# A change to a kernel

A Trainium2 kernel in raw Bass. Each change is traced through the code before it is run; then its result is given, and at the end why.

## The inputs

From the reference program:

~~~python
D_MODEL = 1024
BATCH = 1
SEQ = 256
DEPTH = 2
EPS = 1e-6
D_FF = -(-8 * D_MODEL // (3 * 256)) * 256
POOL_WINDOWS = (2, 4, 8, 16)
POOL_WIDTH = D_MODEL // 2
POOL_GROUP = POOL_WIDTH // len(POOL_WINDOWS)
HGRN_HEADS = 4
HGRN_DK = 128
HGRN_DV = (D_MODEL // 2) // HGRN_HEADS
HGRN_CHUNK = 64
HGRN_KW = HGRN_HEADS * HGRN_DK
HGRN_VW = HGRN_HEADS * HGRN_DV
HYB_IN = POOL_WIDTH + 2 * HGRN_KW + 2 * HGRN_VW
HYB_OUT = POOL_WIDTH + HGRN_VW
DIL_GROUPS = ((128, 1), (512, 4), (2048, 16))
ATT_HEADS_PER_GROUP = 8
ATT_HEAD_DIM = 64
ATT_GROUP_WIDTH = ATT_HEADS_PER_GROUP * ATT_HEAD_DIM
N_ATT_HEADS = len(DIL_GROUPS) * ATT_HEADS_PER_GROUP
ATT_QKV = 3 * len(DIL_GROUPS) * ATT_GROUP_WIDTH
ATT_OUT = ATT_GROUP_WIDTH
REL_BUCKETS = 32
REL_MAX_DIST = 2048
N_HYB = (DEPTH + 1) // 2
N_ATT = DEPTH // 2
D_MIX = D_MODEL
FOX_HEADS = 8
FOX_HEAD_DIM = 64
FOX_WIDTH = FOX_HEADS * FOX_HEAD_DIM
Q_BLOCK = 128
S5_WIDTH = D_MIX - FOX_WIDTH
S5_GROUP = 16
S5_STATE = 64
def setup_inputs(seed=0):
    out = dict(first_inputs(seed))
    for name, value in second_inputs(seed + 1).items():
        if name != "x":
            out[name + "_2"] = value
    return out
def setup_inputs(seed=0):
    import zlib
    import numpy as np
    out = dict(_drawn_inputs(seed))
    spreads = {}
    factors = {'s5_a_re_2': 64.0,
     's5_a_im_2': 33.464,
     's5_log_dt_2': 41.136,
     's5_b_re_2': 40.496,
     's5_b_im_2': 38.424,
     's5_c_re_2': 51.176,
     's5_c_im_2': 43.112,
     's5_b_glu_2': 52.529,
     'mlstm_conv_b_2': 27.375,
     'mlstm_i_bias_2': 36.987,
     'moe_b_group_2': 22.079,
     'moe_b_expert_2': 26.955}
    for name, (base, spread) in spreads.items():
        noise = np.random.default_rng([zlib.crc32(name.encode()), seed]).standard_normal(out[name].shape)
        drawn = base * np.exp(spread * noise) if base else spread * noise
        out[name] = jnp.asarray(drawn.astype(out[name].dtype))
    for name, factor in factors.items():
        out[name] = (out[name] * factor).astype(out[name].dtype)
    return out
~~~

## The kernel

This version passes the check below. Parts that the changes do not touch are left out, as marked.

~~~python
import math
from contextlib import ExitStack
import numpy as np
import concourse.bass as bass
from concourse import mybir
ALU = mybir.AluOpType
ACTF = mybir.ActivationFunctionType
F32 = mybir.dt.float32
F32R = mybir.dt.float32r
I32 = mybir.dt.int32
AX = mybir.AxisListType
P = 128
S = 256
# ... lines 14 to 22 left out
ARENA = 16128
# ... lines 24 to 29 left out
PARAM_COLS = [
    ("c", 8), ("npre", 32), ("adab", 96), ("pscale", 4), ("lbl", 4), ("onorm", 1),
# ... lines 32 to 35 left out
CONST_COLS = [("ident", 128), ("onesd", 128), ("causal", 128), ("hm", 896), ("hsel", 16), ("tt", 256),
# ... lines 37 to 39 left out
    out, at = {}, 0
# ... lines 41 to 46 left out
CO, CN = offsets(CONST_COLS)
AO, AN = offsets(AUX_COLS)
def weight_plan():
# ... lines 50 to 55 left out
        for at, count in ranges:
# ... lines 57 to 70 left out
    for l in range(2):
# ... lines 72 to 75 left out
        else:
# ... lines 77 to 80 left out
            def values(half):
                for g in range(3):
                    k("att_w_qkv", (0,), 3072 + g * 512 + half * 256)
            narrow(0)
            values(0)
            narrow(1)
            narrow(2)
            values(1)
            narrow(3)
            rows("att_w_out", 4)
        first["ffn", l] = len(out)
# ... lines 92 to 94 left out
    for l in range(2):
# ... lines 96 to 99 left out
        else:
            for kind, pair in MLS_ORDER:
                cols("odd_w_in_2", (1024 * "qkvo".index(kind) + pair * 256, 1))
            rows("odd_w_out_2", 8)
        first["moe", l] = len(out)
        for i in range(NJOB * 4 + 1):
            if i < NJOB * 4:
                for part in range(4):
                    out.append(("moe_w_gate_up", "m", (l, i // 4, i % 4), 0, part))
# ... lines 109 to 114 left out
PLAN, FIRST = weight_plan()
# ... lines 116 to 125 left out
    11: (("v", 3, 0), ("v", 3, 1)), 12: (("o", 2, 0),), 13: (("o", 2, 1),), 14: (("o", 3, 0),), 15: (("o", 3, 1),),
}
MLS_SILUS = {2: 1, 5: 2, 10: 3}
WIDE_FFN = (("ffn", 0),)
# ... lines 130 to 135 stand in the diff
    at = 1
    for p in range(2, 12):
        n, part = ADA_PARTS[p]
        if p == 5:
# ... lines 140 to 145 stand in the diff
            if 8 * p + k not in ADA_BEHIND_LEVELS:
                step.setdefault(pieces[k], []).append(8 * p + k)
# ... lines 148 to 155 stand in the diff
ADA_STEP, ADA_TOTAL, ADA_END = ada_plan()
ADA_FIRST = (0, 1, 12, 2, 3, 4, 13, 5, 6, 7, 14, 8, 9, 15, 10, 11)
ADA_BY_PE = (12, 13, 14, 15)
def ada_count(x):
    return x + 1 - sum(1 for y in ADA_BY_PE if y <= x)
def ada_places():
    piece = {x: n for n, xs in ADA_STEP.items() for x in xs}
    piece.update((x, 22) for x in ADA_BEHIND_LEVELS)
    place, count, before, load = [], [], [], {}
    times, last = {}, {}
    for x in range(96):
# ... lines 167 to 178 left out
        times[i] = times.get(i, 0) + 1
        place.append(i)
        count.append(times[i])
        before.append(last.get(i))
        if x >= 20:
            early = piece[x] - (9 if 24 <= x < 28 else 3 if 28 <= x < 32 else 8 if 32 <= x < 40 else 6)
            if 22 <= i < 28:
                early = max(early, FIRST["ffn", 0])
            load.setdefault(max(early, piece.get(before[x], 0)), []).append(x)
        last[i] = x
    return place, count, before, load
ADA_PLACE, ADA_COUNT, ADA_BEFORE, ADA_LOAD = ada_places()
def raw_plan():
    place, count, before = [], [], []
    last, times, near, far = {}, {}, 0, 0
    for n, (_, kind, _, _, _) in enumerate(PLAN):
# ... lines 195 to 201 left out
        times[x] = times.get(x, 0) + 1
        count.append(times[x])
        before.append(last.get(x))
        last[x] = n
# ... lines 206 to 210 left out
class Own:
    def __init__(self, e, sig):
        self.e, self.sig, self.last = e, sig, None
    def __call__(self, ins, sig=None):
# ... lines 215 to 217 left out
        self.last = (sig.sem, sig.n)
        return self.last
    def frees(self, ins, u):
        sem, n = u.free
        ins.then_inc(sem, 1)
        self.last = (sem, n)
        return self.last
    def wait(self, at=None):
        sem, n = at or self.last
# ... lines 227 to 229 left out
        self.b, self.fill, self.free, self.before, self.piece = b, fill, free, before, piece
class Ring:
    def __init__(self, base, fill, free):
        self.base, self.fill, self.free = base, fill, free
        size = len(fill)
        self.i, self.filled, self.freed, self.prior, self.uses = 0, [0] * size, [0] * size, [None] * size, {}
    def take(self, tag, piece, k=1, fill=None, free=None):
# ... lines 237 to 239 left out
        before = []
# ... lines 241 to 243 left out
        last = b + k - 1
        if fill is None:
            self.filled[last] += 1
            fill = (self.fill[last], self.filled[last])
        if free is None:
            self.freed[last] += 1
            free = (self.free[last], self.freed[last])
        u = Use(self.base + b, fill, free, before, piece)
# ... lines 252 to 254 left out
        self.uses[tag] = u
# ... lines 256 to 266 left out
        self.t, self.at, self.end = t, at, end
    def take(self, n):
        at = self.at
# ... lines 270 to 272 left out
def build(nc, a, out):
    ctx = ExitStack()
    with ctx:
# ... lines 276 to 285 left out
        PSA = ctx.enter_context(nc.psum_tensor("PSA", [P, 2048], F32))
        PSB = ctx.enter_context(nc.psum_tensor("PSB", [P, 2048], F32))
        XT = sb("XT", 2048)
        XHL = sb("XHL", 4096, F32R)
        GHF = plain("GHF", 2048)
        GH = sb("GH", 2048, F32R)
        GLF = plain("GLF", 2048)
        GL = sb("GL", 2048, F32R)
        ACC = sb("ACC", 1024)
        AD = sb("AD", 2048)
# ... lines 296 to 304 left out
        AR = sb("AR", ARENA)
        MC = sb("MC", 168)
        SM = sb("SM", 800)
        CT = sb("CT", CN)
# ... lines 309 to 319 left out
        s_sq, s_t2, s_xl, s_diag, s_mu = (sig(f"s_{n}_made") for n in ("sq", "t2", "xl", "diag", "mu"))
        s_xn, s_v, s_y, s_upd, s_fin = (sig(f"s_{n}_made") for n in ("xn", "v", "y", "upd", "fin"))
        s_gh, s_gl = sig("s_gh_made"), sig("s_gl_made")
        ring = Ring(0, [sig(f"s_bank{i}_filled").sem for i in range(4)], [sig(f"s_bank{i}_free").sem for i in range(4)])
# ... lines 324 to 330 stand in the diff
            return PR[0:p, at + a0:at + a0 + n]
        def cst(name, a0=0, n=None, p=P):
            at, w = CO[name]
            n = w - a0 if n is None else n
            return CT[0:p, at + a0:at + a0 + n]
        ident, onesd = cst("ident"), cst("onesd")
# ... lines 337 to 340 left out
        junk, diag = T2[:, :], v3(T2[:, 1792:2048], 2)
# ... lines 342 to 344 left out
        st_post, st_pre, st_ln = (MC[:, 96 + 24 * i:120 + 24 * i] for i in range(3))
        def bank(b, lo=0, hi=512, p=P, p0=0):
            t = PSA if b < 4 else PSB
            o = (b % 4) * 512
            return t[p0:p0 + p, o + lo:o + hi]
        def quarter(t, b):
            return t[:, 512 * b:512 * b + 512]
# ... lines 352 to 355 left out
        def row_of(i, k):
            return ident[0:k, i:i + 1].to_broadcast([k, P])
# ... lines 358 to 364 left out
        ends = sorted(list(FIRST.values())[1:] + [len(PLAN)])
# ... lines 366 to 370 left out
        GLB, at = {}, 0
        for name, n in (("hyb", 3), (("ffn", 0), NF), ("att", 2), (("ffn", 1), NF), ("fox", 4), (("moe", 0), NTURN),
# ... lines 373 to 378 left out
        r = Region(AR, 0, ARENA)
# ... lines 380 to 386 left out
        poolw = v3(T2[:, 0:512], 4)
        ada_at = [AD[:, 1024 * i:1024 * i + 1024] for i in range(2)]
        ada_at += [AR[:, x:x + 1024] for x in range(2048, 15360, 1024)] + [T1[:, 0:1024]]
        ada_at += [YH, AR[:, 13824:14848]]
# ... lines 391 to 397 stand in the diff
        r = Region(AR, 0, ARENA)
        btab = r.take(6144)
        aqf, akf = v3(r.take(3072), 12), v3(r.take(3072), 12)
        avt = v3(r.take(3072), 2)
        apts = [T2[:, 768:1536], r.take(768)]
        aSb = [T1[:, 0:768], T1[:, 768:1536], T2[:, 0:768]]
        aot = GHF[:, 1024:2048]
        r = Region(AR, 0, ARENA)
        YS, fqf, fuf = (v3(r.take(1024), 4) for _ in range(3))
        glu = [T2[:, 1024:1536], T2[:, 1536:2048], RS[:, 512:1024], ACC[:, 512:1024]]
        fkf, fvt = v3(r.take(1024), 4), v3(r.take(1024), 2)
        fcf, fcw = r.take(256)[0:8, :], r.take(256)[0:8, :]
        fot = AR[:, r.at + 256:r.at + 1280]
        fSb, fpts = [r.take(256) for _ in range(3)], [r.take(256) for _ in range(2)]
        fpr = v3(AR[:, r.at:r.at + 1024], 4)
# ... lines 413 to 417 left out
        r = Region(AR, 15312, ARENA)
        foxg, mlsg = v3(r.take(64), 8), r.take(128)
        blk, cblk = AR[:, 1024:2048], AR[:, 2048:3072]
        An_n = v3(AR[:, 3072:3584], 4)
# ... lines 422 to 425 left out
        sHr, Nn = v3(RS[:, 0:512], 4), v3(ACC[:, 0:512], 4)
# ... lines 427 to 430 left out
        fq_at, fk_at = (tuple(v3(x[:, 1024 * y:1024 * y + 1024], 4) for y in range(2)) for x in (GHF, GLF))
        r = Region(AR, 0, ARENA)
# ... lines 433 to 445 left out
        etmp = [AR[:, 15504 + 256 * x:15760 + 256 * x] for x in range(2)]
        ediag = v3(etmp[0], 2)
        r = Region(AR, r.at, 15376)
# ... lines 449 to 497 left out
        s_sil, s_acc, s_eout, s_xp = (sig(f"s_{n}_made") for n in ("sil", "acc", "eout", "xp"))
# ... lines 499 to 505 left out
        def _(e):
            taken = [0]
            def mm(o, l, r, start, stop, skip=False):
                return e.matmul(o, l, r, start=start, stop=stop, skip_group_check=skip)
# ... lines 510 to 513 left out
            def use(tag, k=1, of=ring, fill=None, free=None):
                u = of.take(tag, taken[0] - 1, k, fill, free)
                for sem, n in u.before:
                    e.wait_ge(sem, n)
                return u
            def busy(count, b=None):
                prior = ring.prior[ring.i]
# ... lines 521 to 539 stand in the diff
                    ada_total(ADA_TOTAL[n])
                taken[0] += 1
                e.wait_ge(s_lo.sem, n + 1)
                return n, hi_slot(n), lo_slot(n)
            def half_of_features(u, half, stage):
# ... lines 545 to 560 left out
            def wide_half(u, half, stage):
                n, h, l = piece()
                h, l = v3(h, 4), v3(l, 4)
                for f in range(2):
                    large_and_small = v3(bank(u.b + f), 2)
                    for k in range(4):
# ... lines 567 to 569 left out
                        mm(large_and_small, h[:, k, f * P:(f + 1) * P], xhl[:, :, kk, :], half == k == 0, kk == 7, skip=True)
                        t = mm(large_and_small[:, 1, :], l[:, k, f * P:(f + 1) * P], xh[:, kk, :], False, kk == 7, skip=True)
# ... lines 572 to 602 left out
            def down(i, made, first, last, bank_of=lambda b: 4 + b):
                n, h, l = piece()
                e.wait_ge(s_gl.sem, made)
                for b in range(4):
                    ts, fs = slice(b // 2 * P, b // 2 * P + P), slice(b % 2 * 512, b % 2 * 512 + 512)
                    t = mm3(bank(bank_of(b)), gh[:, i, ts], gl[:, i, ts], h[:, fs], l[:, fs], first, last)
                    if last:
                        t.then_inc(s_y.sem, 1)
                if not last:
                    t.then_inc(s_used.sem, 1)
            def down_by_tiles(rows, made, last, bank_of=lambda b: 4 + b, first=False, between=None):
                ps = []
                for m in range(2):
# ... lines 616 to 618 left out
                    for x, i in enumerate(rows):
                        end = last and x == len(rows) - 1
                        if m == 0:
                            ps.append(piece())
                            e.wait_ge(s_gl.sem, made[x])
                        n, h, l = ps[x]
# ... lines 625 to 632 left out
            def into_features(stage, src, by, ready, each=1):
                st = STAGE[stage]
                for j in range(8):
# ... lines 636 to 640 left out
                    for m in range(2):
                        to, part = bank(u.b, o + m * P, o + m * P + P), src[:, m * 1024 + j * P:m * 1024 + j * P + P]
                        t = e.transpose(to, part, ident) if by is None else mm(to, part, by[m], True, True)
                    if j % each == each - 1:
                        t.then_inc(u.fill[0], 1)
            def into_features_by_tiles(st, by, ready, between):
                us = [use(("tp", st, j), free=(s_t2.sem, 8 * st + j + 2)) for j in range(0, 8, 2)]
                for m in range(2):
                    e.wait_ge(*ready[m])
                    for j in range(8):
                        o, at = j % 2 * 256 + m * P, m * 1024 + j * P
                        to, part = bank(us[j // 2].b, o, o + P), XT[:, at:at + P]
                        t = e.transpose(to, part, ident) if by is None else mm(to, part, by[:, m, :], True, True)
                        if m and j % 2:
                            t.then_inc(us[j // 2].fill[0], 1)
                    if m == 0:
                        for _ in range(between):
                            mm(bank(4, 0, 256), ident, cst("hm", 0, 256), True, True)
            def pre(n):
# ... lines 660 to 666 stand in the diff
                    e.wait_ge(sem, n)
            def layer_norm(k):
                st = STAGE[STAGES[5 + k]]
                for m in range(2):
# ... lines 671 to 680 left out
                    if m == 0:
                        e.wait_ge(s_ta.sem, 8 * k + 4)
                        for _ in range(4):
                            mm(bank(5, 0, 256), ident, cst("hm", 0, 256), True, True)
            def layer_norm_and_logits(k):
                l = k // 2
                st = STAGE["moe", l]
                wr = v3(par("wr", l * 160, 160), 8)
                for m in range(2):
# ... lines 690 to 699 left out
                    if m == 0:
                        e.wait_ge(s_ta.sem, 8 * k + 1)
                        for _ in range(4):
                            mm(bank(5, 0, 256), ident, cst("hm", 0, 256), True, True)
# ... lines 704 to 710 left out
            def turn(i, src, n, made):
                u = use(("pt", i), 1 if n <= 4 else 2, of=pring)
                e.wait_ge(*made)
                for x in range(n):
                    t = e.transpose(bank(u.b + x // 4, (x % 4) * P, (x % 4) * P + P), src[:, x * P:(x + 1) * P], ident)
                t.then_inc(u.fill[0], 1)
            def turn_out(stage, src, tiles):
                us = [use((stage, "tf", f), free=(s_gl.sem, GLB[stage] + f // 2 + 1)) for f in range(0, 4, 2)]
                for m in range(2):
                    e.wait_ge(s_ot.sem, tiles + m + 1)
                    for f in range(4):
                        u = us[f // 2]
                        t = e.transpose(bank(u.b, f % 2 * 256 + m * P, f % 2 * 256 + m * P + P),
                                        src[:, m * 512 + f * P:m * 512 + (f + 1) * P], ident)
# ... lines 725 to 728 left out
            busy(14)
            shifts = use(("ada", 1), of=pring)
            e.wait_ge(s_csil.sem, 1)
            for x in ADA_BY_PE:
                if x == ADA_BY_PE[2]:
                    pre(0)
                if x == ADA_BY_PE[3]:
                    ada_total(0)
                e.wait_ge(s_ada[ADA_PLACE[x]].sem, 16 * ADA_COUNT[x])
                for f in range(8):
                    mm(bank(shifts.b, f, f + 1), ada_at[ADA_PLACE[x]][:, f * P:(f + 1) * P], csil[:, x - 8:x - 7],
# ... lines 740 to 746 stand in the diff
                features(("u", s), "hyb")
            for s in range(2):
                features(("q", s), "hyb")
            for s in range(2):
# ... lines 751 to 760 left out
            def level(li):
                e.wait_ge(s_lev.sem, li + 1)
                for half in range(2):
                    u = use(("lev", li, half), of=pring if li % 2 else ring)
# ... lines 765 to 783 left out
            busy(7)
# ... lines 785 to 791 left out
            e.wait_ge(*pring.uses["lev", 7, 1].free)
# ... lines 793 to 800 left out
            e.wait_ge(*gring.uses["ada", 3].free)
# ... lines 802 to 843 left out
            gated(("ffn", 0), NF, bias_rows)
# ... lines 845 to 850 left out
            def att_scores(i):
# ... lines 852 to 858 left out
                for g in (0, 2, 1) if qt else (0, 1, 2):
                    tile, o = g * 4 + h // 2, (h + g // 2) % 2 * 64
                    t = mm(PSA[:, at + g * n:at + g * n + n],
                           aqf[o:o + 64, tile, qt * P:qt * P + P], akf[o:o + 64, tile, 0:n], True, True, skip=True)
                t.then_inc(u.fill[0], 1)
            def att_value(i):
# ... lines 865 to 868 left out
                e.wait_ge(*pring.uses["pt", i].free)
# ... lines 870 to 882 left out
            def turn_heads(g):
                if g:
                    e.wait_ge(s_gl.sem, GLB["att"] + 1)
                for m in range(2):
                    e.wait_ge(s_ot.sem, 2 * g + m + 1 if g else 2)
                    for f in range(2):
                        at = m * 512 + (2 * g + f) * P
                        t = e.transpose(bank(4, f * 256 + m * P, f * 256 + m * P + P), aot[:, at:at + P], ident)
# ... lines 891 to 907 left out
            for i in range(16):
# ... lines 909 to 911 left out
                for x in ATT_BESIDE.get(i, ()):
# ... lines 913 to 926 left out
            def s5_blocks(at):
                for k, (where, src) in enumerate(((12, cblk), (18, blk), (21, blk2))):
                    if at == where:
                        e.wait_ge(s_s5b.sem, 1 + k)
                        for r in range(2):
                            u = use(("s5t", k, r))
                            for i in range(4):
                                t = e.transpose(bank(u.b, i * P, i * P + P), v4(src, 2, 4)[:, r, i, :], ident)
                            t.then_inc(u.fill[0], 1)
                if at == 24:
                    u = use("s5db")
                    e.wait_ge(*ring.uses["s5t", 0, 1].free)
                    for i in range(4):
                        for r in range(2):
                            for jj in range(4):
                                c = r * 512 + i * P + 32 * jj
                                t = mm(bank(u.b, 32 * i, 32 * i + 32, p=32, p0=32 * jj), blk[:, c:c + 32],
                                       CTt[r][:, i, 32 * jj:32 * jj + 32], r == 0, r == 1, skip=True)
# ... lines 945 to 980 left out
            def fox_value(i):
                h, qt = divmod(i, 2)
                e.wait_ge(*pring.uses["pt", 16 + i].free)
# ... lines 984 to 1003 left out
            def fox_scores(i):
# ... lines 1005 to 1010 left out
                t = mm(bank(u.b, 0, n), fq_at[h % 2][:, h // 2, qt * P:qt * P + P], fk_at[h % 2][:, h // 2, 0:n],
                       False, True, skip=True)
# ... lines 1013 to 1078 left out
            def moe(l):
                stage = ("moe", l)
                def gate_and_up(u, i, part):
# ... lines 1082 to 1084 left out
                    if j in (0, NJOB - 1):
                        tile = j // (NJOB - 1)
                        jh, jl = (x[:, :, tile * P:tile * P + P] for x in (xh, xl))
                        if i % 4 == 0 and part % 2 == 0:
                            e.wait_ge(s_xlj.sem, 4 * l + 2 * tile + part // 2 + 1)
                    else:
                        jh, jl = emix[(j - 1) % 2]
                        if i % 4 == part == 0:
                            e.wait_ge(s_mix.sem, 2 * (NJOB - 2) * l + 2 * j)
                    for k in range(2):
                        kk = 2 * part + k
                        t = mm3(bank(u.b), jh[:, kk, :], jl[:, kk, :], h[:, k, :], lo[:, k, :], kk == 0, kk == 7)
                    t.then_inc(used(n)[0], 1)
                def turn_product(i):
                    u = use((stage, "turned", i), free=(s_gl.sem, GLB[stage] + i + 1))
                    e.wait_ge(*ring.uses[stage, "gu", i].free)
                    for x in range(2):
                        t = e.transpose(bank(u.b, x * P, x * P + P), etmp[i % 2][:, x * P:x * P + P], ident)
# ... lines 1103 to 1124 left out
                def put_back(b, jobs):
                    u = ring.uses[stage, "back", b]
                    for j in jobs:
                        for low, made in enumerate((s_eout, s_eol)):
                            e.wait_ge(made.sem, 2 * NJOB * l + 2 * j + b % 2 + 1)
                            t = mm(bank(u.b), eperm[j][:, b // 2 * P:b // 2 * P + P], quarter(eouts[j][low], b % 2),
                                   j == low == 0, low == 1 and j == NJOB - 1, skip=True)
# ... lines 1132 to 1134 left out
                busy(4)
                gather(l, 0)
                busy(6)
                for i in range(NTURN + 1):
# ... lines 1139 to 1145 left out
                    if i < NTURN:
                        for part in range(1, 4):
                            gate_and_up(u, i, part)
# ... lines 1149 to 1177 left out
            def mls_project(kind, p, half):
                if half == 0:
                    free = (s_pad.sem, 4 * p + 2 * "qk".index(kind) + 2) if kind in "qk" else None
# ... lines 1181 to 1187 left out
            def mls_scores(i):
# ... lines 1189 to 1194 left out
                mm(bank(u.b, 256 + n - P, 256 + n), ident, cst("causal"), True, False, skip=True)
                t = mm(bank(u.b, 256, 256 + n), row_of(h, 8), mg[:, 0:n], False, True, skip=True)
                t.then_inc(u.fill[0], 1)
            def mls_value(i):
# ... lines 1199 to 1201 left out
                e.wait_ge(*pring.uses["pt", 32 + i].free)
# ... lines 1203 to 1215 left out
            for m in range(2):
                e.transpose(bank(u.b, m * 16, m * 16 + 8), mmr[:, m * P:(m + 1) * P], ident[0:8, 0:8])
                t = e.transpose(bank(u.b, m * 16 + 8, m * 16 + 16), mlf[:, m * P:(m + 1) * P], ident[0:8, 0:8])
# ... lines 1219 to 1222 left out
            for i in range(18):
# ... lines 1224 to 1231 left out
                for x in MLS_AT.get(i, ()):
# ... lines 1233 to 1243 left out
        def _(e):
            A = Own(e, s_act)
            high, known = [0], [0]
            def act(o, i, f, bias=0.0, scale=1.0, accum=None):
                if accum is None:
# ... lines 1249 to 1266 left out
            def square(out, src, sum_, bias=0.0):
                A(act(out, src, ACTF.Square, bias=bias, scale=1.0 / 32.0, accum=sum_), s_sq)
            def keep_features(st, j, scale, bias):
                u = ring.uses["tp", st, j - j % 2]
                filled(u)
                A(act(t2[:, j, :], bank(u.b, j % 2 * 256, j % 2 * 256 + 256), ACTF.Identity, bias=bias, scale=scale),
                  s_t2)
            def pre(n):
                for b in range(4):
                    if n:
                        e.wait_ge(s_xn.sem, 4 * (n - 1) + b + 1)
                    square((quarter(junk, 1) if b == 3 else bank(5 + b)) if n == 3 else bank(4 + b) if n else quarter(junk, b), quarter(XT, b), st_pre[:, b:b + 1])
# ... lines 1279 to 1285 stand in the diff
                    keep_features(n, j, sc[:, j:j + 1], shift[:, j:j + 1])
            def post(n, stage):
                for b in range(4):
                    if b % 2 == 0:
                        hi_to(ends[n] + b)
                    e.wait_ge(s_y.sem, 4 * n + b + 1)
                    square(quarter(junk, b), bank(ring.uses["adown", b].b if n == 2 else 4 + b), st_post[:, b:b + 1])
            def layer_norm_by_tiles(k):
                hi_to(ends[4 + k] - 1 + LOOK)
                st = STAGE[STAGES[5 + k]] if k < 3 else None
                def squares(m):
                    e.wait_ge(s_mu.sem, 2 * k + m + 1)
                    square(PSB[:, m * 1024:m * 1024 + 1024], XT[:, m * 1024:m * 1024 + 1024], st_ln[:, 8 + m:9 + m],
                           st_ln[:, 6 + m:7 + m])
                def keep(m, j, each=2):
                    u = ring.uses["tp", st, m, j - j % each]
                    filled(u)
                    A(act(t2[:, j, m * P:m * P + P], bank(u.b, j % each * P, j % each * P + P), ACTF.Identity,
                          bias=par("lnb", k * 8 + j, 1), scale=par("lng", k * 8 + j, 1)), s_t2 if m else s_ta)
# ... lines 1305 to 1318 left out
            def keep_turned(i, n, dst, val):
                u = pring.uses["pt", i]
# ... lines 1321 to 1331 left out
            A(act(csil, par("c"), ACTF.Silu), s_csil)
# ... lines 1333 to 1337 left out
            for s in range(2):
                u = ring.uses["q", s]
                filled(u)
                A.frees(act(Qh[:, s * 512:(s + 1) * 512], bank(u.b), ACTF.Silu), u)
            for s in range(2):
# ... lines 1343 to 1345 left out
                A.frees(act(Kh[:, s * 512:(s + 1) * 512], bank(u.b), ACTF.Sigmoid, scale=-1.0), u)
            for s in range(2):
                u = ring.uses["pp", s]
                filled(u)
                act(YP[:, 2 * s, :], bank(u.b, 0, 256), ACTF.Copy, scale=par("pscale", 2 * s, 1))
                A.frees(act(YP[:, 2 * s + 1, :], bank(u.b, 256, 512), ACTF.Copy, scale=par("pscale", 2 * s + 1, 1)), u)
            A.wait()
            A(e.copy(gh[:, 0:4, :], YP), s_gh)
            for s in range(2):
# ... lines 1355 to 1357 left out
                A.frees(e.copy(hVt[:, :, s * 256:(s + 1) * 256], v3(bank(u.b), 2)), u)
            for s in range(2):
                u = ring.uses["g", s]
                filled(u)
                A.frees(act(Sg[:, s * 512:(s + 1) * 512], bank(u.b), ACTF.Silu), u)
            u = ring.uses["cross"]
            filled(u)
            A.frees(e.copy(A2, v3(bank(u.b), 4)), u)
# ... lines 1366 to 1374 left out
            def gate(stage, i):
# ... lines 1376 to 1379 left out
                if stage not in WIDE_FFN:
                    A.frees(act(tmp, v3(bank(u.b), 2), ACTF.Silu), u)
# ... lines 1382 to 1402 left out
            for i in range(NF):
                gate(("ffn", 0), i)
                high_of(("ffn", 0), i)
            post(1, ("ffn", 0))
            pre(2)
            def query(p, g):
                u = ring.uses["q", p, g]
                filled(u)
                A.frees(act(aqf[:, g * 4 + p, :], bank(u.b, 0, 256), ACTF.Copy, scale=0.125), u)
# ... lines 1412 to 1416 left out
            for i in range(17):
# ... lines 1418 to 1424 left out
                for kind, p, g in ATT_BESIDE.get(i, ()):
# ... lines 1426 to 1437 left out
            for i in range(NF):
                gate(("ffn", 1), i)
                if i == 0:
                    A(act(s_dt, par("ldt"), ACTF.Exp), s_s5a)
# ... lines 1442 to 1449 left out
                for k, where, dst in ((0, 4, CTt), (1, 6, BT), (2, 7, BT2)):
                    if i == where:
                        for r in range(2):
# ... lines 1453 to 1455 left out
                            A.frees(e.copy(dst[r], v3(bank(u.b), 4)), u)
                if i == 8:
                    u = ring.uses["s5db"]
                    filled(u)
                    A.frees(e.copy(DBt, v3(bank(u.b, 0, 128), 4)), u)
# ... lines 1461 to 1466 left out
                high_of(("ffn", 1), i)
            post(3, ("ffn", 1))
            for x in (GHF, GLF):
                A(act(v3(x[:, :], 16), ident.unsqueeze(1).to_broadcast([P, 16, P]), ACTF.Copy, scale=0.0))
# ... lines 1471 to 1518 left out
            for i in range(17):
                if i < 16:
# ... lines 1521 to 1526 left out
                    if i >= 3:
                        e.wait_ge(*pring.uses["pt", 16 + i - 3].fill)
# ... lines 1529 to 1544 left out
            for s in range(2):
                u = ring.uses["glu", s]
                filled(u)
                act(fqf[:, 2 * s, :], bank(u.b, 0, 256), ACTF.Sigmoid, bias=par("bglu", 2 * s, 1))
                A.frees(act(fqf[:, 2 * s + 1, :], bank(u.b, 256, 512), ACTF.Sigmoid, bias=par("bglu", 2 * s + 1, 1)), u)
# ... lines 1550 to 1554 left out
            def moe(l):
# ... lines 1556 to 1561 left out
                def placed(tile):
# ... lines 1563 to 1565 left out
                    A.frees(e.copy(etab[tile], bank(u.b, 256, 264)), u)
# ... lines 1567 to 1579 left out
                def keep_sums(j):
                    n = FIRST[stage] + 24 * j + (27 if j < NJOB - 1 else 23)
                    hi_to(n + LOOK)
                    for half in range(2):
# ... lines 1584 to 1587 left out
                        A(e.copy(quarter(eouts[j][0], half), bank(4 + 2 * (j % 2) + half)), s_eout)
                for m in range(2):
# ... lines 1590 to 1594 left out
                    A(e.copy(v3(T1[:, tile], 8), XT[:, tile].rearrange("p (q k) -> p k q", k=8)), s_xp)
# ... lines 1596 to 1650 left out
            def keep_gates(p):
                u = ring.uses["mo", p]
                filled(u)
                A.frees(e.copy(mog[:, 2 * p:2 * p + 2, :], v3(bank(u.b), 2)), u)
# ... lines 1655 to 1673 left out
            for i in range(17):
# ... lines 1675 to 1683 left out
                for kind, p, half in MLS_AT.get(i, ()):
                    if half and kind in "qk":
                        pad(p, "qk".index(kind))
                if i:
                    keep_turned(32 + i - 1, (i - 1) % 2 + 1, mpts[(i - 1) % 2], 32 + i - 2)
                for kind, p, half in MLS_AT.get(i, ()):
# ... lines 1690 to 1706 left out
        def _(e):
# ... lines 1708 to 1710 left out
            def ts(o, i, s1, s2, op0, op1=None):
                if op1 is None:
# ... lines 1713 to 1716 left out
            def tt(o, i, j, op):
                return e.tensor_tensor(o, i, j, op)
# ... lines 1719 to 1722 left out
            def lo_to(n):
                while low[0] <= min(n, KNOWN[known[0]]):
# ... lines 1725 to 1728 left out
                    for x in ADA_STEP.get(m, ()):
                        ada_step(x)
                    if m in ADA_END:
                        ada_end(ADA_END[m])
# ... lines 1733 to 1737 left out
                e.wait_ge(*u.fill)
            def stage_done(stage, j):
                lo_to(ends[STAGE[stage]] - 2 + LOOK)
                e.wait_ge(s_y.sem, 4 * STAGE[stage] + j + 1)
# ... lines 1742 to 1748 stand in the diff
                else:
                    e.wait_ge(s_adastep.sem, ada_count(x) - 1)
# ... lines 1751 to 1758 stand in the diff
                if part == 2:
                    e.wait_ge(s_gate.sem, 48 * (n + 1))
                    V.wait()
                    ps, o = (PSA if u.b < 4 else PSB), u.b % 4 * 512
                    V.frees(tt(RS[:, :], ps[:, o:o + 1024], RS[:, :], ALU.add), u)
                    V.wait()
                    for half in range(2):
# ... lines 1766 to 1772 stand in the diff
            def rsqrt(v, y, t, sig=None):
                c = math.sqrt(0.375)
                V.wait()
                V(ts(y.bitcast(I32), v.bitcast(I32), -0.5, RSQRT_SEED, ALU.mult, ALU.add))
# ... lines 1777 to 1816 left out
            def diagonals(y):
                V.wait()
                for m in range(2):
                    V(ts(diag[:, m, :], ident, y[:, m:m + 1], None, ALU.mult), s_diag)
            def split_features(st):
                at = [None] * 8
                for j in range(8 + 1):
                    if j < 8:
                        e.wait_ge(s_t2.sem, 8 * st + j + 1)
                        at[j] = V(e.tensor_copy(xh[:, j, :], t2[:, j, :]))
                    i = j - 1
                    if i >= 0:
# ... lines 1829 to 1834 stand in the diff
                    V(ts(diag[:, m, :], ident, y, -1.0, ALU.mult, ALU.mult), s_diag)
                lo_to(ends[n - 1] + 1)
                split_features(n)
            def post(n, stage):
                V.wait()
                for m in range(2):
                    if m == 0 or n in (1, 3):
                        lo_to(ends[n] + m)
                    for b in (2 * m, 2 * m + 1):
                        e.wait_ge(s_sq.sem, 8 * n + 4 + b + 1)
                        ps = bank(ring.uses["adown", b].b if n == 2 else 4 + b)
                        V(stt(quarter(T1, b), ps, -1.0, quarter(RS, b % 2), ALU.mult, ALU.mult))
                    y = negated_root(st_post, m, 8 * n + 6 + 2 * m)
                    V.wait()
                    for b in (2 * m, 2 * m + 1):
                        V(stt(quarter(XT, b), quarter(T1, b), y, quarter(XT, b), ALU.mult, ALU.add), s_xn)
# ... lines 1851 to 1853 left out
            def normed(k, y):
                e.wait_ge(s_lnrow.sem, 32 * (k + 1))
                for m in range(2):
                    tile = slice(m * 1024, m * 1024 + 1024)
                    V(stt(XT[:, tile], T1[:, tile], y[:, m:m + 1], ln_g, ALU.mult, ALU.mult))
                    yield
                    V.wait()
                    V(tt(XT[:, tile], XT[:, tile], ln_b, ALU.add), s_upd if m else s_upa)
                    yield
            def residual(k, b):
                sums = st_ln[:, 0:4]
                e.wait_ge(s_y.sem, 4 * (4 + k) + b + 1)
                ps = bank(ring.uses[("moe", k // 2), "back", b].b if k % 2 else ring.uses["mdown", b].b if k else 4 + b)
                V(e.scalar_tensor_tensor(out=quarter(XT, b), in0=quarter(XT, b), scalar=DN_ALPHA, in1=ps,
# ... lines 1868 to 1875 left out
            def layer_norm_by_tiles(k):
# ... lines 1877 to 1881 left out
                def centred(m, gain):
                    tile, by = slice(m * 1024, m * 1024 + 1024), nmu[:, m:m + 1]
                    if gain is None:
                        V(ts(T1[:, tile], XT[:, tile], by, None, ALU.add))
                    else:
                        V(stt(T1[:, tile], XT[:, tile], by, gain, ALU.add, ALU.mult))
# ... lines 1888 to 1893 left out
                def finished(m):
                    for b in (2 * m, 2 * m + 1):
                        V(stt(quarter(XT, b), quarter(T1, b), y[:, m:m + 1], quarter(ln_b, b % 2), ALU.mult, ALU.add),
# ... lines 1897 to 1899 left out
                for m in range(2):
# ... lines 1901 to 1908 left out
                    if k < 3:
                        V(ts((ediag if k == 1 else diag)[:, m, :], ident, y[:, m:m + 1], None, ALU.mult), s_diag)
# ... lines 1911 to 1927 left out
            V(tt(h_e0, par("lbl"), par("lbl"), ALU.subtract), s_e0)
# ... lines 1929 to 1931 left out
            diagonals(rms(st_pre, 4))
            for x in range(4, 12):
                ada_step(x)
            ada_end(0)
            ada_end(1)
# ... lines 1937 to 1950 left out
            for s in range(2):
                u = ring.uses["u", s]
                filled(u)
                V.frees(e.tensor_copy(U[:, 2 * s:2 * s + 2, 16:272], v3(bank(u.b), 2)), u)
# ... lines 1955 to 1988 left out
            total = Fh
            def halves(h):
                n = 1024 // h
                return (Qh.rearrange("p (n b c) -> p n b c", n=n, b=2), Kh.rearrange("p (n b c) -> p n b c", n=n, b=2),
                        total[:, 0:2 * n].rearrange("p (n b) -> p n b", b=2))
            levels = (0, 1, 2, 4, 8, 16, 32, 64)
            for li, h in enumerate(levels):
                us = [(pring if li % 2 else ring).uses["lev", li, half] for half in range(2)]
# ... lines 1997 to 2005 left out
                else:
# ... lines 2007 to 2010 left out
                    if nh < 128:
                        into = (tot_a if total is not tot_a else tot_b)[:, 0:1024 // nh]
                        V(tt(into, tv[:, :, 0], tv[:, :, 1], ALU.mult))
                        total = tot_a if total is not tot_a else tot_b
                for half, u in enumerate(us):
                    dst = Am[:, 4 * half:4 * half + 4, :]
                    if h == 0:
                        V.frees(tt(dst, v3(bank(u.b), 4), rep(ident, 4), ALU.mult), u)
                    else:
                        mask = cst("hm", (li - 1) * P, P).bitcast(I32)
                        V.frees(e.copy_predicated(dst, rep(mask, 4), v3(bank(u.b), 4)), u)
            ada_end(3)
# ... lines 2023 to 2027 left out
            V.frees(ts(v, bank(ss.b, 0, 256, p=4), 1e-6, None, ALU.add), ss)
            rsqrt(v, y, t, s_rh)
            e.wait_ge(*ring.uses["g", 1].free)
            V.frees(stt(YH, PSA[:, o.b * 512:o.b * 512 + 1024], par("onorm"), Sg, ALU.mult, ALU.mult), o)
# ... lines 2032 to 2111 left out
            for i in range(16):
# ... lines 2113 to 2118 left out
                if i >= 3:
                    e.wait_ge(*pring.uses["pt", i - 3].fill)
# ... lines 2121 to 2398 left out
                V(ts(r_tile, cst("tt", 0, NJOB), r_a, None, ALU.is_gt))
# ... lines 2400 to 2443 left out
                    V(ts(epick[tile][:, m * P:m * P + P], cst("tt", 0, P), r_q[:, m:m + 1], -float(P * tile),
                         ALU.subtract, ALU.is_equal), s_pick)
# ... lines 2446 to 2495 left out
            def conv(c):
# ... lines 2497 to 2501 left out
                acc, at = macc[c % 4], c % 4 // 2 * 8 + 2 * p + c % 2
# ... lines 2503 to 2540 left out
            for i in range(16):
# ... lines 2542 to 2547 left out
                if i >= 3:
                    e.wait_ge(*pring.uses["pt", 32 + i - 3].fill)
# ... lines 2550 to 2585 left out
        def _(e):
# ... lines 2587 to 2619 left out
            def load_ada(x):
                n, part = ADA_PARTS[x // 8]
# ... lines 2622 to 2632 left out
                e.dma_start(ada_at[i], a["ada_w"][n // 2, n % 2][k * P:(k + 1) * P, part * 1024:(part + 1) * 1024]).then_inc(
# ... lines 2634 to 2654 left out
            for m in range(2):
                e.dma_start(XT[:, m * 1024:(m + 1) * 1024], a["x"][m * P:(m + 1) * P, :]).then_inc(s_x.sem, 16)
# ... lines 2657 to 2698 left out
            for b in range(4):
                e.wait_ge(s_fin.sem, b + 1)
                e.dma_start(out[b // 2 * P:b // 2 * P + P, b % 2 * 512:b % 2 * 512 + 512], quarter(XT, b)).then_inc(
# ... lines 2702 to 2707 left out
        at, n = CO[name]
# ... lines 2709 to 2752 left out
        at, n = PO[name]
# ... lines 2754 to 2780 left out
    at = AO["relb"][0]
# ... lines 2782 to 2800 left out
~~~

## The check

Each version is built for the chip and then run in the instruction-level simulator with its race detector on. The run must end, and the outputs must be finite and agree with the reference within bounds. A version can fail by a data race, a semaphore race, a deadlock, NaN or inf, wrong values, a read of memory that it has not written, or a refusal by the build. The simulator fills memory that was never written with NaN and refuses most reads of bytes that still belong to an earlier tile.

## Change 1, to the kernel above

~~~diff
--- before.py
+++ after.py
@@ -130,6 +130,7 @@
 STAGES = list(FIRST)
 ADA_PARTS = [(0, 1), (0, 0), (1, 1), (0, 2), (1, 0), (2, 1), (2, 0), (1, 2), (3, 1), (3, 0), (2, 2), (3, 2)]
 ROWS_LOADED = 12
+ADA_AT_BORDER = {1: (4,), 2: (5, 6), 3: (8, 9)}
 ADA_BEHIND_LEVELS = (32, 33, 34, 35)
 def ada_plan():
     step, total, end = {}, {}, {}
@@ -140,6 +141,8 @@
             at = FIRST["ffn", 0] + 6
         if p == 10:
             at = FIRST["att"] + 2
+        if p == 11:
+            at = FIRST["ffn", 1]
         pieces = {3: (12, 12, 13, 13, 16, 17, 17, 18), 4: (22, 22, 22, 22, 23, 24, 25, 26),
                   9: (82, 83, 84, 85, 86, 87, 88, 88)}.get(p, range(at, at + 8))
         for k in range(8):
@@ -148,8 +151,10 @@
         last = pieces[7]
         if part == 2 and p != 3:
             last = max(last, FIRST[STAGES[n]] + ROWS_LOADED + 8)
-        total[last + 1] = p
-        if p != 3:
+        at_border = any(p in ps for ps in ADA_AT_BORDER.values())
+        if not at_border:
+            total[last + 1] = p
+        if p != 3 and not at_border:
             end[last + (2 if p == 4 else 3 if p < 4 else 4)] = p
         at = last + (4 if p < 5 else 5)
     return step, total, end
@@ -324,7 +329,7 @@
         pring = Ring(6, [sig(f"s_bank{i}_filled").sem for i in (6, 7)], [sig(f"s_bank{i}_free").sem for i in (6, 7)])
         gring = Ring(4, [sig(f"s_bank{i}_filled").sem for i in (4, 5)], [sig(f"s_bank{i}_free").sem for i in (4, 5)])
         def ada_ring(p):
-            return pring if p < 2 else gring if p == 3 else ring
+            return pring if p < 2 else gring if p in (3, 8) else ring
         def par(name, a0=0, n=None, p=P):
             at, w = PO[name]
             n = w - a0 if n is None else n
@@ -391,7 +396,9 @@
         ada_at += [AR[:, x:x + 1024] for x in range(1024, 5120, 1024)]
         ada_at += [AR[:, x:x + 1024] for x in range(7168, 13312, 1024)]
         ada_at += [AR[:, x:x + 1024] for x in (0, 5376)]
-        accs = (ACC[:, :], AR[:, 1024:2048])
+        gh_half, gl_half = GHF[:, 1024:2048], GLF[:, 1024:2048]
+        acc_of = {p: ACC[:, :] for p in range(12)}
+        acc_of.update({1: AR[:, 1024:2048], 5: gh_half, 6: AR[:, 13312:14336], 8: gl_half, 10: gh_half, 11: gh_half})
         tmp_at = {1: 15104, 3: 0}
         tmps = {j: [v3(AR[:, x + 512 * i:x + 512 * i + 512], 2) for i in range(2)] for j, x in tmp_at.items()}
         aux2 = AR[:, 6144:6144 + AN - 1024]
@@ -521,19 +528,22 @@
                 if prior and b is None:
                     e.wait_ge(*prior)
                 for _ in range(count):
-                    mm(bank(ring.base + ring.i if b is None else b, 0, 256), ident, CT[:, 0:256], True, True)
-            def ada_total(p):
+                    mm(bank(ring.base + ring.i if b is None else b, 256, 512), ident, CT[:, 0:256], True, True)
+            def ada_total(p, at=0):
                 n, part = ADA_PARTS[p]
-                acc = accs[p == 1]
-                u = use(("ada", p), 2 if part == 2 else 1, of=ada_ring(p))
+                acc = acc_of[p]
+                if at == 0:
+                    use(("ada", p), 2 if part == 2 else 1, of=ada_ring(p))
+                u = ada_ring(p).uses["ada", p] if at == 0 else gring.uses["ada", 8]
                 e.wait_ge(s_adastep.sem, ada_count(8 * p + 7))
                 if part == 2:
                     for half in range(2):
                         t = mm(bank(u.b + half), onesd, acc[:, half * 512:half * 512 + 512], True, True)
                 else:
                     for f in range(8):
-                        t = mm(bank(u.b, f, f + 1), acc[:, f * P:(f + 1) * P], onesd[:, 0:1], True, True)
-                t.then_inc(u.fill[0], 1)
+                        t = mm(bank(u.b, at + f, at + f + 1), acc[:, f * P:(f + 1) * P], onesd[:, 0:1], True, True)
+                if p != 8:
+                    t.then_inc(u.fill[0], 1)
             def piece():
                 n = taken[0]
                 if n in ADA_TOTAL:
@@ -660,7 +670,18 @@
                 if n == 0:
                     into_features(STAGES[n], XT, (diag[:, 0, :], diag[:, 1, :]), [(s_diag.sem, 2)] * 2, 2)
                     return
-                busy(17 if n == 1 else 13, 4 if n == 3 else None)
+                if n == 1:
+                    ada_total(4)
+                    busy(13)
+                if n == 2:
+                    ada_total(5)
+                    busy(2)
+                    ada_total(6)
+                    busy(4)
+                if n == 3:
+                    ada_total(8)
+                    ada_total(9, 8)
+                    busy(6, 4)
                 into_features_by_tiles(n, diag, [(s_diag.sem, 2 * n + m + 1) for m in range(2)], 0)
             def wait_sums_read(stage):
                 for sem, n in psb_free(stage):
@@ -740,7 +761,7 @@
                        x == ADA_BY_PE[0] and f == 0, False, skip=True)
             e.wait_ge(s_adastep.sem, ada_count(15))
             for f in range(8):
-                t = mm(bank(shifts.b, f, f + 1), accs[1][:, f * P:(f + 1) * P], onesd[:, 0:1], False, f == 7, skip=True)
+                t = mm(bank(shifts.b, f, f + 1), acc_of[1][:, f * P:(f + 1) * P], onesd[:, 0:1], False, f == 7, skip=True)
             t.then_inc(shifts.fill[0], 1)
             e.wait_ge(s_rest.sem, 32)
             for s in range(2):
@@ -1279,7 +1300,8 @@
                 shift, sc = MC[:, n * 24:n * 24 + 8], MC[:, n * 24 + 8:n * 24 + 16]
                 if n == 0:
                     hi_to(0)
-                e.wait_ge(*(ring if n else pring).uses["ada", ADA_PARTS.index((n, 0))].free)
+                shifts = pring.uses["ada", 1] if n == 0 else gring.uses["ada", 8] if n == 3 else ring.uses["ada", 2 * n + 2]
+                e.wait_ge(*shifts.free)
                 for j in range(8):
                     if n == 0 and j == 4:
                         hi_to(1)
@@ -1742,7 +1764,7 @@
             def ada_step(x):
                 p, k = divmod(x, 8)
                 i = ADA_PLACE[x]
-                acc, w = accs[p == 1], ada_at[i]
+                acc, w = acc_of[p], ada_at[i]
                 e.wait_ge(s_ada[i].sem, 16 * ADA_COUNT[x])
                 if k == 0:
                     V(ts(acc, w, csil_d[:, 0:1], None, ALU.mult), s_adastep)
@@ -1751,8 +1773,9 @@
                     V(stt(acc, w, csil_d[:, k:k + 1], acc, ALU.mult, ALU.add), s_adastep)
             def ada_end(p):
                 n, part = ADA_PARTS[p]
-                u = ada_ring(p).uses["ada", p]
-                if p == 4:
+                at = 8 if p == 9 else 0
+                u = gring.uses["ada", 8] if p == 9 else ada_ring(p).uses["ada", p]
+                if p in ADA_AT_BORDER.get(n, ()):
                     e.wait_ge(*u.fill)
                 else:
                     filled(u)
@@ -1766,7 +1789,11 @@
                         V(tt(quarter(RS, half), quarter(RS, half), post_row[half], ALU.mult))
                     return
                 m = MC[:, n * 24 + part * 8:n * 24 + part * 8 + 8]
-                V.frees(tt(m, bank(u.b, 0, 8), par("adab", n * 24 + part * 8, 8), ALU.add), u)
+                t = tt(m, bank(u.b, at, at + 8), par("adab", n * 24 + part * 8, 8), ALU.add)
+                if p == 8:
+                    V(t)
+                else:
+                    V.frees(t, u)
                 if part == 1:
                     V.wait()
                     V(stt(m, m, 1.0, par("npre", n * 8, 8), ALU.add, ALU.mult))
@@ -1829,6 +1856,8 @@
                         V.wait(at[i])
                         V(tt(xl[:, i, :], t2[:, i, :], xh[:, i, :].bitcast(F32), ALU.subtract), s_xl)
             def pre(n):
+                for p in ADA_AT_BORDER[n]:
+                    ada_end(p)
                 for m in range(2):
                     y = negated_root(st_pre, m, 8 * n + 2 + 2 * m)
                     V.wait()
~~~

### Trace

1. Hunks in order.
- `ADA_AT_BORDER` = {1:(4,), 2:(5,6), 3:(8,9)}.
- p=11 steps move to `FIRST["ffn", 1]`.
- The border parts leave `total` and `end`.
- `ada_ring(8)` becomes gring (banks 4, 5).
- `accs` becomes `acc_of`: ACC by default, AR 1024:2048 for 1 as before, the GHF half for 5, 10 and 11, AR 13312:14336 for 6, the GLF half for 8.
- `busy` writes columns 256:512.
- `ada_total` gets a column offset, and p=8 does not increment fill.
- PE `pre(n)` issues the totals, then a shorter `busy`.
- The early shifts matmul uses `acc_of[1]`, the same bytes as before.
- Scalar `pre` waits on other free counts.
- `ada_step` picks `acc_of[p]`.
- `ada_end` reads at offset 8 for p=9, and p=8 does not free.
- Vector `pre` calls `ada_end` for the border parts.

2. Do scalar waits name existing uses? For n=1 the key is `2 * n + 2` = 4, which is (1,0). For n=2 it is 6, which is (2,0). For n=3 it is gring "ada",8, whose only free comes from `ada_end(9)`. Python order: PE traces first and registers the uses. For n=2 the scale from p=5 is finished on the Vector queue before p=6's free increment. For n=3 the `stt` of p=8 also precedes p=9's `V.frees`. Names and counts agree.

3. Fill and free of gring "ada",8. `use` is called once, for `at == 0`, and books one fill and one free. `if p != 8: t.then_inc(u.fill[0], 1)` gives exactly one increment, from p=9. `ada_end(8)` and `ada_end(9)` both wait for it, and `V.frees` runs only for 9. The counts balance at one each.

4. Could the border totals deadlock? PE `ada_total(4)` waits for `ada_count(39)`. The last p=4 step is at piece 26, so it does not depend on this border. The last steps of 5 and 6 come inside ffn 0, and those of 9 end at piece 88. Vector's `ada_end` waits only for the total, which PE issues before the diagonal wait in `into_features_by_tiles`. No cycle appears; `ada_end` at the border uses a plain `wait_ge`, so it needs no further `lo_to`.

5. Is `ADA_AT_BORDER[0]` looked up? The Vector code for n=0 uses `diagonals(rms(st_pre, 4))` directly and calls `ada_end(0)` and `ada_end(1)` itself. The shown code gives no call of Vector `pre(0)`.

6. Lifetimes of the accumulators. p=5 sits in the GHF half until `pre(2)`. p=10 starts at `FIRST["att"] + 2`, after Vector has waited for p=5's fill in `pre(2)`, so the reuse is ordered. p=7 and p=9 share ACC: p=7's total comes at its last piece plus 1, before the steps of 9 at 82. p=6's AR 13312:14336 clears the six load slots ending at 13312 and tmps[1] at 15104. Place 17, AR 13824:14848, does overlap it; which x uses that place is left out.

7. Does `aot = GHF[:, 1024:2048]` overwrite p=10 before its total? The total's piece is `max(FIRST["att"] + 9, FIRST["att"] + 20) + 1`, that is att + 21. If narrow takes six pieces and values six, that is in `narrow(2)`, needed by head 4, i=8. `turn_heads` waits for s_ot 2, then 3 and 4, which suggests that the output is stored in groups of four heads, after i=7. Writes then follow PE work behind the total. The storing lines and ATT_BESIDE are left out, so this stays open with a likely close. p=11 begins at ffn 1, after the transposes of `aot`. Its total stays at FIRST + 21, before `post(3)` and the zeroing of GHF.

8. PSUM at border 1 and border 2. `ada_total(4)` takes a ring slot; `busy(13)` writes the next slot `ring.base + ring.i` after its `prior` wait. Border 2 has `ada_total(5)`, `busy(2)`, `ada_total(6)`, `busy(4)`: each busy writes the slot after the latest total. While Vector reads p=5's bank, PE fills later slots. Four banks suffice, and the squares go to banks 4 to 7.

9. PSUM at border 3. The shown gring use is ("ada", 3) with k=2, slots 0 and 1; the next take wraps to slot 0, bank 4. PE order: `ada_total(8)` into bank 4 columns 0:8, `ada_total(9, 8)` into 8:16 with the fill increment, then `busy(6, 4)`. In `busy`, `if prior and b is None` skips any wait for an explicit b, so six matmuls go to `bank(4, 256, 512)` at once.

10. What does Vector do then? `ada_end(8)` runs `e.wait_ge(*u.fill)`, met by the last matmul of p=9, then `tt(m, bank(u.b, at, at + 8), ...)` reads bank 4 columns 0:8 on all 128 partitions. `ada_end(9)` reads columns 8:16 shortly after. No wait orders these reads with the six matmuls in the same bank. Both start from the same moment: fill rises and PE goes straight on.

11. Do disjoint columns protect it? They protect the bytes: 0:16 against 256:512, and the totals are already finished, so the start flags of busy do not change them. The Trainium skill's "PSUM — Partial Sum Buffer" states that a TensorE write and a VectorE read in one bank × quadrant collide even at disjoint columns, with wrong read data and an error. Here all four quadrants are shared. The old version had p=8 and p=9 in ring banks 0 to 3, read long before, and only filler in bank 4; scalar squares for n=3 use `bank(5 + b)` and junk, leaving bank 4 out. The new read breaks that separation.

12. Other users of bank 4: `turn_heads` transposes end there, and `turn_heads(1)` waits for s_gl before its rewrite; the out-projection's gl dependence covers the last read. Ffn 1's later accumulation into bank 4 depends on features made after both `ada_end` calls. These close.

13. Weighing. Semaphore counts, names and wait order hold. The accumulator in `aot` bytes depends on unseen lines but probably holds. The fault met on essentially every schedule is the unordered pair at border 3: PE `busy(6, 4)` against Vector's reads of bank 4. Its bytes are disjoint, so a detector that looks only at bytes would let it through and the values would be right; one that applies the bank rule stops there. The forecast is a PSUM bank conflict, with real doubt left for a pass.

Verdict before the run: it fails with a data race (chance of passing: 48 in 100).

### Result

The version failed with a data race.

~~~text
PsumBankConflict: PSUM bank conflict (core 0): DVE READ(PSB) and the earlier PE WRITE(PSB) both use PSUM bank 4, partitions 0-31, and nothing orders them: the earlier instruction is PE instruction #2961 and engine DVE is only synchronized with PE instructions through #2955.
Prior Instruction I-3449 :  PE Matmult out=[dt.float32@PSB_set+256:[[2048, 128], [1, 256]]] in=[dt.float32@CT_set:[[1558, 128], [1, 256]], dt.float32@CT_set:[[1558, 128], [1, 128]]] start_tensor_calc=True stop_tensor_calc=True tile_size=(128, 128) tile_position=(0, 0) 
Current Instruction I-13857 : DVE TensorTensor wait:S[s_bank4_filled]>=1 out=[dt.float32@MC_set+80:[[168, 128], [1, 8]]] in=[dt.float32@PSB_set:[[2048, 128], [1, 8]], dt.float32@PR_set+120:[[1732, 128], [1, 8]]] op=AluOpType.add  update:S[s_dve_step]++1
~~~

## Trying a fix

Steps 9 to 11 found this fault. PE #2961 is a matmul of `busy(6, 4)`, writing `PSB` columns 256:512; the DVE read into `MC_set+80` is `ada_end(8)`, whose `s_bank4_filled` wait of 1 orders it only through #2955. PE needs the free count of "ada", 8 before that filler.

~~~diff
--- before.py
+++ after.py
@@ -682,4 +682,5 @@
                     ada_total(8)
                     ada_total(9, 8)
+                    e.wait_ge(*gring.uses["ada", 8].free)
                     busy(6, 4)
                 into_features_by_tiles(n, diag, [(s_diag.sem, 2 * n + m + 1) for m in range(2)], 0)
~~~

The free increment rides on the read of `ada_end(9)`, which follows that of `ada_end(8)` on Vector, so both reads end before PE writes bank 4 again. The fill is issued before the new wait, and neither `ada_end` needs anything later from PE, so no cycle arises. Fill and free counts stay at one each. The other borders put filler in a later ring slot. What remains is a fault past border 3, such as the moved p=11 loads, whose places are partly unseen. Chance of passing: 82 in 100.

The patched version passed the check.

The run confirms that waiting for the free count of "ada", 8 clears the conflict and causes no deadlock; the patched version was not run on a chip. The patch cures the fault and keeps both totals in bank 4. It gives up the overlap of the six fillers with Vector's two reads. Taking p=8 and p=9 out of `gring` would also separate them, but would take back that part of the change.

## Why change 1 failed

The deciding rule comes from the PSUM page of the Trainium skill: a TensorE write and a VectorE read in one bank × quadrant at the same time collide even at disjoint columns, with wrong read data and status 1004. Before the change p=8 and p=9 were totalled in `ring`, banks 0 to 3, so the unwaited filler of this border shared bank 4 with no such read. On a chip the read could therefore return wrong data whenever the two overlap in time; this was not run.

The trace in hindsight. The forecast was right, and steps 9 to 11 decided it. Step 6 is incomplete: place 13 of `ada_at`, AR 13312:14336 from `range(2048, 15360, 1024)`, is the very range given to p=6, and the trace names only place 17. Step 7's `aot` order rested on left-out lines, and step 6 left the load places over p=6's range open. The patched version keeps these accumulators and passes the check, which settles both for the simulator only.

To carry over. When a result moves into a PSUM bank that also receives filler matmuls, check that the filler and the read are ordered by a wait, or that they use different banks or different quadrants, since disjoint columns do not separate two engines.
